# A change to a kernel

A Trainium2 kernel in raw Bass. Each change is traced through the code before it is run; then its result is given, and at the end why.

## The inputs

From the reference program:

~~~python
D_MODEL = 1024
BATCH = 1
SEQ = 1024
DEPTH = 1
DEC_BATCH = 8
DEC_SEQ = 1
PAST_LEN = 2048
PAGE_SIZE = 128
HEAD_DIM = 64
NSA_HEADS = 8
NSA_GROUPS = 2
HPG = NSA_HEADS // NSA_GROUPS
ROT_DIM = HEAD_DIM // 4
ROPE_THETA = 500000.0
CMP_BLK = 32
CMP_STRIDE = 16
CMP_HID = HEAD_DIM
SLC_BLK = 64
N_SEL = 16
WINDOW = 512
Q_BLK = 128
HG_HEADS = 4
HG_FDIM = 128
HG_IDIM = 128
HG_CHUNK = 64
D_FF = 2816
CONV_W = 3
EPS = 1e-6
NEG = -1e30
NSA_WIDTH = NSA_HEADS * HEAD_DIM
KV_WIDTH = NSA_GROUPS * HEAD_DIM
HG_FWIDTH = HG_HEADS * HG_FDIM
HG_IWIDTH = HG_HEADS * HG_IDIM
IN_SPLITS = (NSA_WIDTH, KV_WIDTH, KV_WIDTH, KV_WIDTH, KV_WIDTH, KV_WIDTH, KV_WIDTH, 3 * NSA_HEADS,
             HG_FWIDTH, HG_FWIDTH, HG_IWIDTH, HG_IWIDTH, D_MODEL, D_MODEL)
N_IN = sum(IN_SPLITS)
kernel_name = 'nsa_hgrn2_gated_hybrid_step'
~~~

The reference program's inputs, by name, type and shape:

~~~text
x_prompt: float32 [1, 1024, 1024]
x_sample: float32 [8, 1, 1024]
cache_cmp_k: float32 [1, 160, 128, 2, 64]
cache_cmp_v: float32 [1, 160, 128, 2, 64]
cache_slc_k: float32 [1, 160, 128, 2, 64]
cache_slc_v: float32 [1, 160, 128, 2, 64]
cache_win_k: float32 [1, 8, 512, 2, 64]
cache_win_v: float32 [1, 8, 512, 2, 64]
state_hgrn: float32 [1, 8, 4, 128, 128]
state_ffn_conv: float32 [1, 8, 2, 2816]
page_table: int32 [8, 16]
c_prompt: float32 [1, 1024]
c_sample: float32 [8, 1024]
ada_w: float32 [1, 1024, 6144]
ada_b: float32 [1, 6144]
norm_attn: float32 [1, 1024]
norm_ffn: float32 [1, 1024]
w_in: float32 [1, 1024, 5400]
q_gain: float32 [1, 64]
k_gain: float32 [1, 3, 64]
cmp_w1: float32 [1, 2, 2048, 64]
cmp_w2: float32 [1, 2, 64, 64]
cmp_pe: float32 [1, 2, 32, 64]
hg_lb: float32 [2, 512]
hg_norm: float32 [1, 128]
w_br_nsa: float32 [1, 512, 1024]
w_br_hg: float32 [1, 512, 1024]
w_out: float32 [1, 1024, 1024]
w_up: float32 [1, 1024, 5632]
conv_w: float32 [1, 3, 2816]
conv_b: float32 [1, 2816]
w_down: float32 [1, 2816, 1024]
~~~

## The kernel

This version passes the check below. Parts that the changes do not touch are left out, as marked.

~~~python
import math
import numpy as np
import concourse.bass as bass
import concourse.mybir as mybir
F32 = mybir.dt.float32
F32R = mybir.dt.float32r
BF16 = mybir.dt.bfloat16
I32 = mybir.dt.int32
U32 = mybir.dt.uint32
U8 = mybir.dt.uint8
ALU = mybir.AluOpType
ACT = mybir.ActivationFunctionType
AX = mybir.AxisListType
P = 128
D = 1024
KT = D // P
SEQ = 1024
NB = 8
TOK = SEQ + NB
TT = SEQ // P
CH = TOK // 3
HD = 64
NH = 8
NG = 2
HPG = NH // NG
# ... lines 26 to 36 left out
NS_S = PAST // SLC + 1
WIN = 512
HGH = 4
DFF = 2816
FT = DFF // P
# ... lines 42 to 47 left out
SH1, SC1, G1, SH2, SC2, G2 = (KT * i for i in range(6))
class Core:
    pass
class Unit:
    def __init__(self, kind, t, h, lo, n, last):
        self.kind, self.t, self.h, self.lo, self.n, self.last = kind, t, h, lo, n, last
def rows_of(t):
    return P if t < TT else NB
class Chain:
    def __init__(self, sem):
        self.sem, self.base, self.n, self.per = sem, 0, 0, None
    def link(self, eng, ins):
        self.n += 1
        ins.then_inc(self.sem, 1)
        eng.wait_ge(self.sem, self.base + self.n)
    def enter(self, i, per):
        self.before = self.base + self.n
# ... lines 65 to 71 left out
    add = np.zeros((P, 2, P), np.float32)
# ... lines 73 to 106 left out
def allocate(nc):
# ... lines 108 to 120 left out
    s.xT, s.xT_r = view(x, 0, KT, TOK), x_short(0, KT, TOK)
    s.hT = sb("hT", [P, KT, TOK], F32R)
    s.ring, s.ring_short = region("ring", 8192)
    s.work, s.work_short = region("work", 25904)
    s.ident = sb("ident", [P, P], F32)
    s.identb = sb("identb", [P, P], BF16)
    s.ones = sb("ones", [P, P], F32)
    s.add = sb("add", [P, 2, P], BF16)
# ... lines 129 to 132 left out
    s.mod = sb("mod", [P, 6 * KT, NB + 1], F32)
    s.A1 = sb("A1", [P, KT, NB + 1], F32)
    s.A2 = sb("A2", [P, KT, NB + 1], F32)
    s.cT = sb("cT", [P, KT, NB + 1], F32)
    s.eps = sb("eps", [P, 1], F32)
    s.gidx = sb("gidx", [P, NB], U32)
    s.psall = nc.alloc_psum_tensor("psall", [P, 8 * 512], F32)
    s.ps = [s.psall[:, 512 * i:512 * (i + 1)] for i in range(8)]
    s.stage_sems = []
    def sem(name):
        s.stage_sems.append(nc.alloc_semaphore(name))
        return s.stage_sems[-1]
    s.sem = sem
    s.dve_chain = Chain(nc.alloc_semaphore("dve_chain"))
    s.act_chain = Chain(nc.alloc_semaphore("act_chain"))
    s.pool_chain = Chain(nc.alloc_semaphore("pool_chain"))
# ... lines 149 to 159 left out
def wait(eng, sem, value):
    if not isinstance(value, int) or value > 0:
        eng.wait_ge(sem, value)
# ... lines 163 to 166 left out
def view(t, start, *shape):
    n = 1
    for x in shape:
        n *= x
    v = t[:, start:start + n]
    if len(shape) == 1:
        return v
    names = "abcd"[:len(shape)]
# ... lines 175 to 181 stand in the diff
    c_tm = view(s.work, 9472, D)
    add_f = view(s.work, 10496, 2, P)
    panel = [view(s.ring, 2048 * i, KT, 256) for i in range(4)]
    x_in, c_in = s.sem("m_x_in"), s.sem("m_c_in")
    loaded = [s.sem(f"m_loaded{i}") for i in range(4)]
    panel_used, tr_done = s.sem("m_panel_used"), s.sem("m_tr_done")
    evac_v, evac_a, ada_done = s.sem("m_evac_v"), s.sem("m_evac_a"), s.sem("m_ada_done")
    ready = s.sem("m_cT_ready")
    ada = T["ada_w"].rearrange("(k p) n -> p k n", p=P)
    NGRP = 2 * (TT + 1)
    PANELS = G1 * P // 256
    s.spilled = s.sem("m_spilled")
    with nc.Block() as block:
        @block.sync
        def _(sp):
            sp.dma_start(s.ident[:, :], T["c_ident"]).then_inc(c_in, 16)
            sp.dma_start(c_tm[0:1, :], T["c_prompt"]).then_inc(c_in, 16)
            sp.dma_start(c_tm[1:NB + 1, :], T["c_sample"]).then_inc(c_in, 16)
            for n in range(PANELS):
                wait(sp, panel_used, n - 3)
                sp.dma_start(panel[n % 4], ada[:, :, n * 256:(n + 1) * 256]).then_inc(loaded[n % 4], 16)
            sp.wait_ge(evac_v, 3 + TT + 1)
            sp.wait_ge(evac_a, TT + 1)
            sp.dma_start(T["x_spill"], s.xT[:, :, :]).then_inc(s.spilled, 16)
        @block.scalar
        def _(act):
# ... lines 208 to 218 left out
            act.dma_start(s.rope[0:NB, TT, :], T["c_rope"][SEQ:TOK]).then_inc(x_in, 16)
            act.dma_start(s.gain[:, 0, :], T["q_gain"].partition_broadcast(P).rearrange("p a d -> p (a d)")).then_inc(x_in, 16)
            act.dma_start(s.gain[:, 1:4, :], T["k_gain"][0].partition_broadcast(P)).then_inc(x_in, 16)
            for g in range(1, NGRP, 2):
                t, half = g // 2, g % 2
                n = rows_of(t)
                act.wait_ge(tr_done, 4 + g)
# ... lines 226 to 237 stand in the diff
            for g in range(NGRP):
                t, half = g // 2, g % 2
                n = rows_of(t)
                if g < 2:
                    pe.wait_ge(evac_v, 3)
                elif g >= 4:
                    if g % 2:
                        pe.wait_ge(evac_a, (g - 4) // 2 + 1)
                    else:
                        pe.wait_ge(evac_v, 3 + (g - 4) // 2 + 1)
                for j in range(4):
                    k = 4 * half + j
# ... lines 250 to 264 stand in the diff
        def _(v):
            ch = s.dve_chain
            v.memset(s.ones[:, :], 1.0)
            ch.link(v, v.memset(s.eps[:, :], EPS))
            v.wait_ge(tr_done, 1)
            v.tensor_copy(s.cT[:, :, :], view(s.ps[1], 0, KT, 9)).then_inc(ready, 1)
# ... lines 271 to 275 left out
            v.tensor_copy(s.vec[:, 0:73], s.ps[2][:, 0:73]).then_inc(evac_v, 1)
            v.tensor_copy(s.conv[:, :, :], view(s.ps[3], 0, 4, FT)).then_inc(evac_v, 1)
            v.wait_ge(evac_v, 2)
            v.nop().then_inc(evac_v, 1)
            for g in range(0, NGRP, 2):
# ... lines 281 to 283 left out
                v.tensor_copy(s.xT[:, 4 * half:4 * half + 4, t * P:t * P + n],
                              view(s.ps[2 + g % 4], 0, 4, P)[:, :, 0:n]).then_inc(evac_v, 1)
            v.wait_ge(ada_done, 1)
            finish_modulation(s, v, 0, G1, s.ps[0])
            scale_gain(s, v, s.A1, SC1, 48)
def finish_modulation(s, v, first, end, ps):
    n = end - first
    s.dve_chain.link(v, v.tensor_tensor(s.mod[:, first:end, :], view(ps, 0, n, 9),
                                        bc(s.vec[:, first:end].unsqueeze(2), (P, n, 9)), ALU.add))
def scale_gain(s, v, A, scale, gain):
# ... lines 294 to 375 stand in the diff
        home, short = (s.ring, s.work), (s.ring_short, s.work_short)
        self.raw = [view(home[g % 2], 4096, KT, w) for g, (_, w) in enumerate(self.groups)]
        self.hi, self.lo = ([short[g % 2](at, KT, w) for g, (_, w) in enumerate(self.groups)] for at in (0, 4096))
        self.loaded = [s.sem(f"t_w{i}") for i in range(4)]
        self.w_in = T["w_in"][0].rearrange("(k p) n -> p k n", p=P)
    def load(self, eng, g):
        c, w = self.groups[g]
        eng.dma_start(self.raw[g], self.w_in[:, :, c:c + w]).then_inc(self.loaded[g], 16)
# ... lines 384 to 390 stand in the diff
    F = 21576
    sq = [view(s.work, F + 512 * i, 512) for i in range(2)]
# ... lines 393 to 400 left out
    squared, summed, rstd_ready = s.sem("t_squared"), s.sem("t_summed"), s.sem("t_rstd")
# ... lines 402 to 405 left out
    with nc.Block() as block:
        @block.gpsimd
        def _(pool):
# ... lines 409 to 420 stand in the diff
                st = kn[u % 2]
                sp.wait_ge(normed, u + 1)
                sp.wait_ge(copied, u + 1)
                rows = slice(t * P, t * P + P)
# ... lines 425 to 446 left out
        def _(pe):
# ... lines 448 to 464 left out
            for u in range(UNITS):
                g, t = u // NT, u % NT
                n, w = rows_of(t), groups[g][1]
                if t == 0:
                    pe.wait_ge(split, g + 1)
                if u >= n_psum:
                    pe.wait_ge(act_free, u - n_psum + 1)
# ... lines 472 to 477 stand in the diff
                turn(u - 1)
        @block.scalar
        def _(act):
            ch = s.act_chain
            def evacuate(u):
# ... lines 483 to 485 left out
                cols = slice(t * P, t * P + n)
                if g == 0:
                    src = view(s.ps[6 + u % 2], 0, HPG, P)[:, :, 0:n]
                    act.activation(s.qT[:, :, cols], src, ACT.Copy).then_inc(turn_read, 1)
# ... lines 490 to 495 stand in the diff
                ps = s.ps[u % n_psum]
                act.wait_ge(mm, u + 1)
# ... lines 498 to 504 left out
                if u >= 2:
                    act.wait_ge(summed, u - 1)
                if g == 0:
                    act.activation(sq[u % 2][0:n, :], ps[0:n, :], ACT.Square).then_inc(squared, 1)
# ... lines 509 to 518 left out
                act.wait_ge(squared, u + 1)
# ... lines 520 to 523 left out
                act.wait_ge(summed, u + 1)
                st = stat[u % 2]
                ch.link(act, act.activation(st[0:n, 8:16], st[0:n, 0:8], ACT.Ln, bias=s.eps[0:n, 0:1],
                                            scale=1.0 / HD))
                act.activation(st[0:n, 16:24], st[0:n, 8:16], ACT.Exp, scale=-0.5).then_inc(rstd_ready, 1)
        @block.vector
        def _(v):
            ch = s.dve_chain
            for i in range(2):
                ch.link(v, v.memset(stat[i], 1.0))
            ch.link(v, v.tensor_scalar(s.gain[:, 0, :], s.gain[:, 0, :], SCALE, None, ALU.mult))
            def cut_weights(g):
# ... lines 536 to 547 stand in the diff
                    cut_weights(u // NT + 1)
                g, t = u // NT, u % NT
                n = rows_of(t)
                ps, st, sqt = s.ps[u % n_psum], stat[u % 2], sq[u % 2]
# ... lines 552 to 561 left out
                v.wait_ge(squared, u + 1)
                sums = st[0:n, 0:kinds * heads].rearrange("p (k h) -> p k h", k=kinds)
                v.tensor_reduce(sums, parts(sqt), AX.X, ALU.add).then_inc(summed, 1)
                v.wait_ge(rstd_ready, u + 1)
                shape = (n, kinds, heads, HD)
                rstd = st[0:n, 16:16 + kinds * heads].rearrange("p (k h) -> p k h", k=kinds).unsqueeze(3)
# ... lines 568 to 594 left out
def stage_compress(nc, s, T):
# ... lines 596 to 612 left out
    evac_a, evac_v = s.sem("c_evac_a"), s.sem("c_evac_v")
    lift, summed, gelu, placed = s.sem("c_lift"), s.sem("c_summed"), s.sem("c_gelu"), s.sem("c_placed")
# ... lines 615 to 639 left out
        def _(sp):
            for a in range(2):
                for r in range(2):
                    sp.dma_start(w1[:, a, :, r * HD:(r + 1) * HD],
                                 T["cmp_w1"][0, a, r * 1024:(r + 1) * 1024].rearrange("(e q) h -> q e h", q=P)
                                 ).then_inc(small, 16)
                sp.dma_start(w2[0:HD, a, :], T["cmp_w2"][0, 0]).then_inc(small, 16)
            sp.dma_start(pe_rows[0:32, :], T["cmp_pe"][0].rearrange("a (r q) d -> (a r) (q d)", q=2)).then_inc(small, 16)
            sp.dma_start(w2[0:HD, 2, :], T["cmp_w2"][0, 1]).then_inc(small, 16)
            sp.dma_start(sub, T["c_sub"]).then_inc(small, 16)
            sp.dma_start(pages.bitcast(I32), T["page_rows"]).then_inc(small, 16)
            for a, src in enumerate((T["p_ck"], T["p_cv"])):
                sp.dma_start(rows[a][0:NSUB_P].rearrange("p t c -> p (t c)"),
                             src[0, 0].rearrange("(n t) g d -> n (t g d)", t=CMP_STRIDE)).then_inc(prompt_in[a], 16)
        @block.gpsimd
        def _(pool):
            pool.wait_ge(idx_ready, 1)
            for b in range(NB):
                for a, src in enumerate((T["cache_cmp_k"], T["cache_cmp_v"])):
                    pool.wait_ge(turned, 4 * (2 * b + a) + 4)
                    pool.indirect_dma_start(
                        out=rows[a].rearrange("p t c -> p (t c)"), out_offset=None,
                        in_=src[0].rearrange("n (j t) g d -> (n j) (t g d)", t=CMP_STRIDE),
                        in_offset=bass.IndirectOffsetOnAxis(ap=s.gidx[:, b:b + 1], axis=0)).then_inc(rows_in[a], 16)
# ... lines 664 to 766 left out
    part = view(s.ring, 5120, 512)
# ... lines 768 to 814 left out
        def _(sp):
            sp.dma_start(cmp_add_f, T["c_cmp_add"]).then_inc(masks_in, 16)
            sp.dma_start(cmp_mul, T["c_cmp_mul"]).then_inc(masks_in, 16)
        @block.gpsimd
        def _(pool):
            for new, old in ((T["s_wk"], T["cache_win_k"]), (T["s_wv"], T["cache_win_v"])):
                pool.dma_start(new[0, :, 0:WIN - 1].rearrange("b t g d -> b (t g d)"),
                               old[0, :, 1:WIN].rearrange("b t g d -> b (t g d)")).then_inc(window_out, 16)
            pool.wait_ge(window_out, 32)
# ... lines 824 to 1023 left out
    turned, evac_v, evac_a = s.sem("d_turned"), s.sem("d_evac_v"), s.sem("d_evac_a")
# ... lines 1025 to 1031 left out
        def _(sp):
            sp.dma_start(gate, T["gate_rows"].rearrange("b (h c) -> (b h) c", c=3)).then_inc(small, 16)
            sp.dma_start(own, T["c_own"]).then_inc(small, 16)
            sp.dma_start(over[0:NC_S], T["c_over"]).then_inc(small, 16)
            sp.dma_start(lower, T["c_lower"]).then_inc(small, 16)
            sp.wait_ge(turned, 4 * NB)
            for b in range(NB):
                sp.dma_start(win_keys[b], T["cache_win_k"][0, b].rearrange("(p t) g d -> p t (g d)", t=4)).then_inc(wk_in, 16)
            sp.wait_ge(vals_used, NB)
            for b in range(NB):
                sp.dma_start(win_vals[b], T["cache_win_v"][0, b].rearrange("(p t) g d -> p t (g d)", t=4)).then_inc(wv_in, 16)
# ... lines 1043 to 1284 left out
def stage_hgrn(nc, s, T):
    kinds = (C_HQ, C_HF, C_HG)
    w_in = T["w_in"][0].rearrange("(k p) n -> p k n", p=P)
    raw = [view(s.ring, 2048 * i + 1024, KT, P) for i in range(2)]
    w_hi, w_lo = ([s.ring_short(2048 * i + at, KT, P) for i in range(2)] for at in (0, 1024))
# ... lines 1290 to 1293 left out
    S = view(s.ring, 7168, TT, P)
# ... lines 1295 to 1301 left out
    dec, dec_d, ssq, rstd, lnv = (st[:, 24 + 8 * i:32 + 8 * i] for i in range(5))
    od, sqd, lnd, rstd_d, part = (st[:, 64 + 8 * i:72 + 8 * i] for i in range(5))
    w_loaded = [s.sem(f"g_w{i}") for i in range(2)]
    cut, split = s.sem("g_cut"), s.sem("g_split")
# ... lines 1306 to 1313 left out
    rstd_ready, o_ready, o_scaled, o_turned, o_read = (s.sem(f"g_{n}") for n in ("rstd", "o", "o_scaled", "o_turned", "o_read"))
# ... lines 1315 to 1318 left out
    with nc.Block() as block:
        @block.sync
        def _(sp):
            sp.dma_start(kdT.bitcast(I32), T["c_levels"]).then_inc(masks_in, 16)
            for h in range(HGH):
                for i, c in enumerate(kinds):
                    j = 3 * h + i
                    wait(sp, projected, 3 * (j - 1))
                    sp.dma_start(raw[j % 2], w_in[:, :, c + h * P:c + (h + 1) * P]).then_inc(w_loaded[j % 2], 16)
# ... lines 1328 to 1334 left out
            def take_low(j):
                pool.wait_ge(cut, j + 1)
                low(pool, w_lo[j % 2], raw[j % 2], w_hi[j % 2]).then_inc(split, 1)
# ... lines 1338 to 1480 left out
        def _(v):
# ... lines 1482 to 1520 left out
            def attend(h, u):
# ... lines 1522 to 1558 left out
                if u == 3:
                    v.wait_ge(updates, h + 1)
                    wait(v, states_out, 32 * h)
                    src = view(s.psall, 6 * 512, TT, P)
# ... lines 1563 to 1596 left out
def stage_mix(nc, s, T):
# ... lines 1598 to 1602 left out
    raw = [view(t, at + 2048, 2, KT, P) for t, at in base]
    w_hi, w_lo = ([short(at + o, 2, KT, P) for short, at in ((s.ring_short, 0), (s.work_short, 16512))]
                  for o in (0, 2048))
    w_br = [view(t, at + 4096, 2, 4, P) for t, at in base]
    panel = [view(s.ring, 5120 + 1024 * i, KT, P) for i in range(2)]
    sig = [view(s.work, 21632 + 1032 * i, TOK) for i in range(2)]
    part = view(s.work, 23696, TOK)
    mix = view(s.work, 8256, KT * TOK)
    loaded = [s.sem(f"x_loaded{i}") for i in range(2)]
    panel_in = [s.sem(f"x_panel_in{i}") for i in range(2)]
    panel_used, ada_done, cut, split = s.sem("x_panel_used"), s.sem("x_ada_done"), s.sem("x_cut"), s.sem("x_split")
    free_a, free_v, product_done = s.sem("x_free_a"), s.sem("x_free_v"), s.sem("x_product")
    LATE = G1
    with nc.Block() as block:
# ... lines 1617 to 1642 left out
        def _(pool):
            with pool.Fori(0, KT // 2) as i:
                for h in range(2):
                    pool.wait_ge(cut, 2 * i + h + 1)
                    low(pool, w_lo[h], raw[h], w_hi[h]).then_inc(split, 1)
        @block.tensor
        def _(pe):
            def modulate(n, q):
                pe.wait_ge(panel_in[q % 2], 32 * n + 16 * (q // 2) + 16)
                for k in range(KT):
                    last = pe.matmul(s.ps[6][:, bass.ds((4 * n + q) * 9, 9)], panel[q % 2][:, k, :], s.cT[:, k, :],
                                     start=(k == 0), stop=(k == KT - 1))
                last.then_inc(panel_used, 1)
            with pe.Fori(0, KT // 2) as i:
                for h in range(2):
                    n = 2 * i + h
                    pe.wait_ge(split, n + 1)
                    for kind in range(4):
                        branch = kind // 2
                        for c in range(3):
# ... lines 1663 to 1669 left out
                            else:
                                src = s.oH if branch else s.oN
# ... lines 1672 to 1678 left out
        def _(act):
            act.sem_inc(free_a, 3)
            with act.Fori(0, KT // 2) as i:
                for h in range(2):
                    n = 2 * i + h
                    for branch in range(2):
                        act.wait_ge(free_v, 6 * n + (3 if branch else 1))
                        for c in range(3):
                            act.wait_ge(product_done, 12 * n + 6 * branch + c + 1)
                            act.activation(sig[branch][:, c * CH:(c + 1) * CH], s.ps[c][:, 0:CH],
                                           ACT.Sigmoid).then_inc(free_a, 1)
        @block.vector
        def _(v):
# ... lines 1692 to 1717 left out
            for h in range(2):
                body(KT - 2 + h, h, 0, False)
# ... lines 1720 to 1726 stand in the diff
    w_hi, w_lo = ([s.ring_short(2048 * i + at, KT, P) for i in range(2)] for at in (0, 1024))
    part = view(s.ring, 4096, NB)
    loaded = [s.sem(f"w_loaded{i}") for i in range(2)]
# ... lines 1730 to 1735 stand in the diff
            for n in range(2):
                sp.dma_start(raw[n], w[:, :, n * P:(n + 1) * P]).then_inc(loaded[n], 16)
            sp.dma_start(s.xT[:, :, :], T["x_spill"]).then_inc(x_in, 16)
            for n in range(2, KT):
                sp.wait_ge(made, 3 * (n - 1))
                sp.dma_start(raw[n % 2], w[:, :, n * P:(n + 1) * P]).then_inc(loaded[n % 2], 16)
        @block.gpsimd
        def _(pool):
            for n in range(KT):
                if n == 1:
                    for k in range(2, KT, 3):
                        pool.wait_ge(mix_cut, k + 1)
                        low(pool, mix_lo[:, k, :], mix[:, k, :], mix_hi[:, k, :]).then_inc(mix_ready_p, 1)
                pool.wait_ge(cut, n + 1)
                low(pool, w_lo[n % 2], raw[n % 2], w_hi[n % 2]).then_inc(split, 1)
        @block.tensor
# ... lines 1752 to 1759 stand in the diff
                            pe.wait_ge(mix_ready_p, (k + 1) // 3)
                        else:
                            pe.wait_ge(mix_ready, k + 1 - (k + 1) // 3)
                        for c in range(3):
                            cols = slice(c * CH, (c + 1) * CH)
                            last = product(pe, s.ps[c][:, 0:CH], (w_hi[0][:, k, :], w_lo[0][:, k, :]),
                                           (mix_hi[:, k, cols], mix_lo[:, k, cols]), k == 0, k == KT - 1)
                            if k == KT - 1:
# ... lines 1768 to 1781 stand in the diff
            def cut_weights(n):
                v.wait_ge(loaded[n % 2], 16 * (n // 2 + 1))
                high(v, w_hi[n % 2], raw[n % 2]).then_inc(cut, 1)
            cut_weights(0)
            cut_weights(1)
            for k in range(KT):
                if k % 3 != 2:
                    v.wait_ge(mix_cut, k + 1)
                    low(v, mix_lo[:, k, :], mix[:, k, :], mix_hi[:, k, :]).then_inc(mix_ready, 1)
# ... lines 1791 to 1797 stand in the diff
                    last = v.scalar_tensor_tensor(out=at, in0=ps[:, 0:m], scalar=s.mod[:, G1 + n, 0:1], in1=at,
                                                  op0=ALU.mult, op1=ALU.add)
                    if c < 2:
                        last.then_inc(added, 1)
                ch.link(v, v.tensor_tensor(part, ps[:, m:CH], s.mod[:, G1 + n, 1:NB + 1], ALU.mult))
                ch.link(v, v.tensor_tensor(s.xT[:, n, SEQ:TOK], s.xT[:, n, SEQ:TOK], part, ALU.add))
                v.nop().then_inc(added, 1)
                if n + 2 < KT:
                    cut_weights(n + 2)
class UpWeights:
    def __init__(self, s, T):
        self.raw = [view(s.ring, 4096 * f + 2048, 2, KT, P) for f in range(2)]
        self.split = [[s.ring_short(4096 * f + 2048 * i, 2, KT, P) for i in range(2)] for f in range(2)]
        self.rows = view(s.work, 19208, DFF)
        self.loaded, self.rows_in = [s.sem(f"f_up_in{i}") for i in range(2)], s.sem("f_rows_in")
        self.w_up = T["w_up"].rearrange("(k p) n -> p k n", p=P)
        self.state = T["state_ffn_conv"]
    def load(self, sp, f, h):
        for part in range(2):
            sp.dma_start(self.raw[h][:, part], self.w_up[:, :, bass.ds(part * DFF + f * P, P)]).then_inc(self.loaded[h], 16)
    def load_ahead(self, sp):
# ... lines 1819 to 1825 stand in the diff
    a = [view(s.work, 12384 + 2064 * i, 2, TOK) for i in range(2)]
    aH, aL = ([s.work_short(at + 2064 * i, 2, TOK) for i in range(2)] for at in (8256, 12384))
    u = view(s.work, 16512, SEQ + 2)
    y = view(s.work, 17540, TOK)
    tails = view(s.work, 18572, FT * (NB + 2))
    bufT = view(s.work, 18792, FT * 2 * NB)
    dec = view(s.work, 19144, KT, NB)
    rows = up_weights.rows
    raw_d = view(s.work, 19208 + 2048, 2, D)
    wd = [s.work_short(19208 + 2048 * i, 2, D) for i in range(2)]
    raw_u, wu, up_in, load_up = up_weights.raw, up_weights.split, up_weights.loaded, up_weights.load
    dn_in, up_cut, dn_cut = s.sem("f_dn_in"), s.sem("f_up_cut"), s.sem("f_dn_cut")
    up_split, dn_split, a_ready = s.sem("f_up_split"), s.sem("f_dn_split"), s.sem("f_a_ready")
    u_made, v_made, d_made, added = s.sem("f_u_made"), s.sem("f_v_made"), s.sem("f_d_made"), s.sem("f_added")
# ... lines 1840 to 1843 left out
    def groups(eng, body, per=None, ch=None):
# ... lines 1845 to 1853 left out
    with nc.Block() as block:
        @block.sync
        def _(sp):
# ... lines 1857 to 1862 stand in the diff
                    f = 2 * g + 2 + h
                    sp.wait_ge(v_made, 3 * (f - 1))
# ... lines 1865 to 1872 left out
        def _(pool):
            pool.dma_start(T["s_cf"][0, :, 0], T["state_ffn_conv"][0, :, 1]).then_inc(buf_out, 16)
            def low_up(f, h):
                pool.wait_ge(up_cut, f + 1)
                low(pool, wu[h][1], raw_u[h], wu[h][0]).then_inc(up_split, 1)
# ... lines 1878 to 1896 left out
        def _(pe):
            pe.sem_inc(d_made, 1)
            pe.wait_ge(up_weights.rows_in, 16)
# ... lines 1900 to 1904 left out
            def body(g, par, up, down):
                for h in range(2 if up else 0):
                    f = 2 * g + h
                    pe.wait_ge(up_split, f + 1)
                    for part, (read, made) in enumerate(((u_read, u_made), (v_read, v_made))):
                        pe.wait_ge(read, 3 * f + 1)
# ... lines 1911 to 1916 stand in the diff
                if down:
                    pe.wait_ge(dn_split, g)
                    pe.wait_ge(a_ready, 2 * g)
                    for n in range(KT):
                        for c in range(3):
                            cols = slice(c * CH, (c + 1) * CH)
                            pe.wait_ge(added, 24 * (g - 1) + 3 * n + c + 1)
# ... lines 1924 to 1928 left out
            pe.wait_ge(added, 24 * GR + 2)
# ... lines 1930 to 1935 left out
                    last.then_inc(turned, 1)
# ... lines 1937 to 1942 stand in the diff
                for h in range(2 if up else 0):
                    f = 2 * g + h
                    act.wait_ge(conv_v, f + 1)
                    for c in range(3):
                        m = CH if c < 2 else CH - NB
                        act.wait_ge(u_made, 3 * f + c + 1)
                        last = act.activation(u[:, 2 + c * CH:2 + c * CH + m], s.ps[c][:, 0:m], ACT.Copy)
# ... lines 1950 to 1955 left out
                    tap, bias = conv[:, bass.ds(2 * FT + f, 1)], conv[:, bass.ds(3 * FT + f, 1)]
                    act.wait_ge(v_read, 3 * f + 1)
                    act.activation(y[:, 0:SEQ], u[:, 2:SEQ + 2], ACT.Identity, scale=tap, bias=bias)
                    act.activation(y[:, SEQ:TOK], tails[:, bass.ds(10 * f + 2, NB)], ACT.Identity, scale=tap,
                                   bias=bias).then_inc(conv_a, 1)
# ... lines 1961 to 1964 left out
        def _(v):
# ... lines 1966 to 1971 stand in the diff
            v.wait_ge(copied, 1)
# ... lines 1973 to 1983 stand in the diff
                ch.link(v, v.scalar_tensor_tensor(out=y[:, 0:SEQ], in0=u[:, 1:SEQ + 1], scalar=taps[1],
# ... lines 1985 to 1987 left out
                yd = y[:, SEQ:TOK]
# ... lines 1989 to 1992 left out
            def hidden(f, h, par):
                whole, hi, lo = (t[par][:, h, :] for t in (a, aH, aL))
                v.wait_ge(silu_done, f + 1)
                for c in range(3):
                    cols = slice(c * CH, (c + 1) * CH)
                    v.wait_ge(v_made, 3 * f + c + 1)
# ... lines 1999 to 2005 left out
            def body(g, par, up, down, more=True):
                if up:
                    cut_up(2 * g + 1, 1, g + 1)
                if down:
                    v.wait_ge(dn_in, 16 * g)
                    v.wait_ge(d_made, 24 * (g - 1) + 1)
                    high(v, wd[0], raw_d).then_inc(dn_cut, 1)
# ... lines 2013 to 2018 left out
                if down:
                    for n in range(KT):
                        for c in range(3):
                            m = CH if c < 2 else CH - NB
                            ps = s.ps[6 + (3 * n + c) % 2]
                            v.wait_ge(d_made, 24 * (g - 1) + 3 * n + c + 2)
                            if c == 2:
                                ch.link(v, v.tensor_tensor(dec[:, n, :], dec[:, n, :], ps[:, m:CH], ALU.add))
                            at = x[:, n, c * CH:c * CH + m]
                            v.scalar_tensor_tensor(out=at, in0=ps[:, 0:m], scalar=s.mod[:, G2 + n, 0:1], in1=at,
# ... lines 2029 to 2035 stand in the diff
                body(2 * i + 1, 1, True, True)
# ... lines 2037 to 2041 left out
            v.wait_ge(added, 24 * GR + 2)
# ... lines 2043 to 2048 left out
def stage_output(nc, s, T):
# ... lines 2050 to 2052 left out
    with nc.Block() as block:
        @block.tensor
        def _(pe):
            for t in range(TT + 1):
                n = rows_of(t)
                for half in range(2):
                    g = 2 * t + half
                    wait(pe, done[half], t - 3)
                    for j in range(4):
                        last = pe.transpose(s.ps[g % 8][0:n, j * P:(j + 1) * P],
                                            s.xT[:, 4 * half + j, t * P:t * P + n], s.ident[:, :])
                    last.then_inc(turned, 1)
        def copy_half(eng, copy, half):
            for t in range(TT + 1):
                n = rows_of(t)
                eng.wait_ge(turned, 2 * t + half + 1)
                wait(eng, sent[t % 2], 16 * (t // 2))
                copy(y[t % 2][0:n, 512 * half:512 * (half + 1)], s.ps[(2 * t + half) % 8][0:n, :]).then_inc(done[half], 1)
        @block.vector
        def _(v):
            copy_half(v, v.tensor_copy, 0)
        @block.scalar
        def _(act):
            copy_half(act, lambda o, i: act.activation(o, i, ACT.Copy), 1)
        @block.sync
        def _(sp):
            for t in range(TT + 1):
                for half in range(2):
                    sp.wait_ge(done[half], t + 1)
                dst = T["y_prompt"][0, t * P:(t + 1) * P] if t < TT else T["y_sample"][:, 0]
                sp.dma_start(dst, y[t % 2][0:rows_of(t), :]).then_inc(sent[t % 2], 16)
            for b in range(2):
# ... lines 2085 to 2104 stand in the diff
        "norm_attn", "norm_ffn", "w_in", "q_gain", "k_gain", "cmp_w1", "cmp_w2", "cmp_pe", "hg_lb", "hg_norm",
        "w_br_nsa", "w_br_hg", "w_out", "w_up", "conv_w", "conv_b", "w_down"]
_OUTS = [("y_prompt", (1, SEQ, D)), ("y_sample", (NB, 1, D)),
# ... lines 2108 to 2117 left out
    arrays, T = {}, {}
# ... lines 2119 to 2122 left out
        T[name] = nc.dram_tensor(f"in_{name}", a.shape, mybir.dt.from_np(a.dtype), kind="ExternalInput").ap()
    for name, shape in _OUTS:
        T[name] = nc.dram_tensor(f"out_{name}", shape, F32, kind="ExternalOutput").ap()
# ... lines 2126 to 2135 left out
~~~

## The check

Each version is built for the chip and then run in the instruction-level simulator with its race detector on. The run must end, and the outputs must be finite and agree with the reference within bounds. A version can fail by a data race, a semaphore race, a deadlock, NaN or inf, wrong values, a read of memory that it has not written, or a refusal by the build. The simulator fills memory that was never written with NaN and refuses most reads of bytes that still belong to an earlier tile.

## Change 1, to the kernel above

~~~diff
--- before.py
+++ after.py
@@ -175,7 +175,64 @@
     return v.rearrange(f"p ({' '.join(names)}) -> p {' '.join(names)}", **dict(zip(names, shape)))
 def bc(ap, shape):
     return ap.to_broadcast(list(shape))
-def stage_modulation(nc, s, T):
+def high(eng, hi, src):
+    return eng.tensor_copy(hi, src)
+def low(eng, lo, src, hi):
+    return eng.tensor_tensor(lo, src, hi, ALU.subtract)
+def product(pe, out, w, x, first, last):
+    pe.matmul(out, w[0], x[0], start=first, stop=False)
+    pe.matmul(out, w[0], x[1], start=False, stop=False)
+    return pe.matmul(out, w[1], x[0], start=False, stop=last)
+class Norm:
+    def __init__(self, s, name, A, shift, t, lo, sq, logs, rstd, banks):
+        self.s, self.A, self.shift, self.t, self.lo = s, A, shift, t, lo
+        self.sq, self.logs, self.rstd, self.banks = sq, logs, rstd, banks
+        self.squared, self.summed, self.rstd_ready = (s.sem(f"{name}_{x}") for x in ("squared", "summed", "rstd"))
+        self.scaled, self.hi_ready, self.ready = (s.sem(f"{name}_{x}") for x in ("scaled", "hi", "ready"))
+    def square(self, act, k):
+        wait(act, self.summed, k - 1)
+        act.activation(self.sq[k % 2], self.s.xT[:, k, :], ACT.Square).then_inc(self.squared, 1)
+    def sum(self, pe, k):
+        pe.wait_ge(self.squared, k + 1)
+        for c in range(3):
+            last = pe.matmul(self.s.ps[self.banks[c]][:, 0:CH], self.s.ones[:, :], self.sq[k % 2][:, c * CH:(c + 1) * CH],
+                             start=(k == 0), stop=(k == KT - 1))
+        last.then_inc(self.summed, 1)
+    def root(self, act):
+        s = self.s
+        act.wait_ge(self.summed, KT)
+        for c in range(3):
+            last = act.activation(self.logs[:, c * CH:(c + 1) * CH], s.ps[self.banks[c]][:, 0:CH], ACT.Ln,
+                                  bias=s.eps[:, 0:1], scale=1.0 / D)
+        s.act_chain.link(act, last)
+        act.activation(self.rstd, self.logs, ACT.Exp, scale=-0.5).then_inc(self.rstd_ready, 1)
+        act.wait_ge(self.rstd_ready, 1)
+    def take_high(self, act):
+        s = self.s
+        for k in range(KT):
+            act.wait_ge(self.scaled, k + 1)
+            act.activation(s.hT[:, k, 0:SEQ], self.t[:, k, 0:SEQ], ACT.Identity,
+                           bias=s.mod[:, self.shift + k, 0:1]).then_inc(self.hi_ready, 1)
+    def scale_and_take_low(self, v):
+        s, ch, t = self.s, self.s.dve_chain, self.t
+        dec = slice(SEQ, TOK)
+        part = self.logs[:, 0:KT * NB].rearrange("p (k b) -> p k b", b=NB)
+        ch.link(v, v.tensor_tensor(part, s.xT[:, :, dec], self.A[:, :, 1:NB + 1], ALU.mult))
+        ch.link(v, v.tensor_tensor(part, part, bc(self.rstd[:, dec].unsqueeze(1), (P, KT, NB)), ALU.mult))
+        ch.link(v, v.tensor_tensor(t[:, :, dec], part, s.mod[:, self.shift:self.shift + KT, 1:NB + 1], ALU.add))
+        ch.link(v, high(v, s.hT[:, :, dec], t[:, :, dec]))
+        ch.link(v, low(v, self.lo[:, :, dec], t[:, :, dec], s.hT[:, :, dec]))
+        def take_low(k):
+            v.wait_ge(self.hi_ready, k + 1)
+            v.scalar_tensor_tensor(out=self.lo[:, k, 0:SEQ], in0=t[:, k, 0:SEQ], scalar=s.mod[:, self.shift + k, 0:1],
+                                   in1=s.hT[:, k, 0:SEQ], op0=ALU.add, op1=ALU.subtract).then_inc(self.ready, 1)
+        for k in range(KT):
+            v.scalar_tensor_tensor(out=t[:, k, 0:SEQ], in0=s.xT[:, k, 0:SEQ], scalar=self.A[:, k, 0:1],
+                                   in1=self.rstd[:, 0:SEQ], op0=ALU.mult, op1=ALU.mult).then_inc(self.scaled, 1)
+            if k >= 1:
+                take_low(k - 1)
+        take_low(KT - 1)
+def stage_modulation(nc, s, T, norm, projections):
     x_tm = view(s.work, 0, TT + 1, D)
     rows = view(s.work, 9216, P)
     crow = view(s.work, 9344, P)
@@ -226,12 +283,28 @@
                 act.activation(s.xT[:, 4 * half:4 * half + 4, t * P:t * P + n],
                                view(s.ps[2 + g % 4], 0, 4, P)[:, :, 0:n], ACT.Copy).then_inc(evac_a, 1)
             act.wait_ge(x_in, 224)
+            act.wait_ge(evac_v, 3 + TT + 1)
+            act.wait_ge(evac_a, TT + 1)
+            for k in range(KT):
+                norm.square(act, k)
+            norm.root(act)
         @block.tensor
         def _(pe):
             pe.wait_ge(c_in, 48)
             for k in range(KT):
                 last = pe.transpose(s.ps[1][:, 9 * k:9 * k + 9], c_tm[0:9, k * P:(k + 1) * P], s.ident[0:9, 0:9])
             last.then_inc(tr_done, 1)
+            def modulate(n):
+                pe.wait_ge(loaded[n % 4], 16 * (n // 4 + 1))
+                for h in range(2):
+                    for k in range(KT):
+                        last = pe.matmul(s.ps[0][:, (2 * n + h) * 9:(2 * n + h + 1) * 9],
+                                         panel[n % 4][:, k, h * P:(h + 1) * P], s.cT[:, k, :],
+                                         start=(k == 0), stop=(k == KT - 1))
+                last.then_inc(panel_used, 1)
+            pe.wait_ge(ready, 1)
+            for n in range(2):
+                modulate(n)
             pe.wait_ge(x_in, 224)
             pe.transpose(s.ps[2][:, 0:73], rows[0:73, :], s.ident[0:73, 0:73]).then_inc(tr_done, 1)
             pe.transpose(s.ps[3][:, 0:88], crow[0:88, :], s.ident[0:88, 0:88]).then_inc(tr_done, 1)
@@ -250,15 +323,12 @@
                     last = pe.transpose(s.ps[2 + g % 4][:, j * P:j * P + n], x_tm[0:n, t, k * P:(k + 1) * P],
                                         s.ident[0:n, 0:n])
                 last.then_inc(tr_done, 1)
-            pe.wait_ge(ready, 1)
-            for n in range(PANELS):
-                pe.wait_ge(loaded[n % 4], 16 * (n // 4 + 1))
-                for h in range(2):
-                    for k in range(KT):
-                        last = pe.matmul(s.ps[0][:, (2 * n + h) * 9:(2 * n + h + 1) * 9],
-                                         panel[n % 4][:, k, h * P:(h + 1) * P], s.cT[:, k, :],
-                                         start=(k == 0), stop=(k == KT - 1))
-                last.then_inc(panel_used, 1)
+            for n in range(2, 5):
+                modulate(n)
+            for k in range(KT):
+                norm.sum(pe, k)
+            for n in range(5, PANELS):
+                modulate(n)
             pe.wait_ge(panel_used, PANELS)
             pe.sem_inc(ada_done, 1)
         @block.vector
@@ -294,82 +364,6 @@
     ch = s.dve_chain
     ch.link(v, v.tensor_scalar(A[:, :, :], s.mod[:, scale:scale + KT, :], 1.0, None, ALU.add))
     ch.link(v, v.tensor_tensor(A[:, :, :], A[:, :, :], bc(s.vec[:, gain:gain + KT].unsqueeze(2), (P, KT, 9)), ALU.mult))
-def high(eng, hi, src):
-    return eng.tensor_copy(hi, src)
-def low(eng, lo, src, hi):
-    return eng.tensor_tensor(lo, src, hi, ALU.subtract)
-def product(pe, out, w, x, first, last):
-    pe.matmul(out, w[0], x[0], start=first, stop=False)
-    pe.matmul(out, w[0], x[1], start=False, stop=False)
-    return pe.matmul(out, w[1], x[0], start=False, stop=last)
-def stage_norm(nc, s, name, A, shift, hi, lo, lo_r, load_ahead, spilled=None):
-    sq = [view(s.work, 8256 + 1032 * i, TOK) for i in range(2)]
-    lnv = view(s.work, 10320, TOK)
-    rstd = view(s.work, 11352, TOK)
-    tmp = view(s.work, 12384, KT, NB)
-    squared, summed, used = s.sem(f"{name}_squared"), s.sem(f"{name}_summed"), s.sem(f"{name}_used")
-    rstd_ready, scaled, shifted = s.sem(f"{name}_rstd"), s.sem(f"{name}_scaled"), s.sem(f"{name}_shifted")
-    cut = s.sem(f"{name}_cut")
-    h = lo
-    with nc.Block() as block:
-        @block.sync
-        def _(sp):
-            load_ahead(sp)
-        @block.scalar
-        def _(act):
-            ch = s.act_chain
-            for k in range(KT):
-                if k >= 2:
-                    act.wait_ge(used, k - 1)
-                act.activation(sq[k % 2], s.xT[:, k, :], ACT.Square).then_inc(squared, 1)
-            act.wait_ge(summed, 1)
-            for c in range(3):
-                last = act.activation(lnv[:, c * CH:(c + 1) * CH], s.ps[c][:, 0:CH], ACT.Ln,
-                                      bias=s.eps[:, 0:1], scale=1.0 / D)
-            ch.link(act, last)
-            act.activation(rstd, lnv, ACT.Exp, scale=-0.5).then_inc(rstd_ready, 1)
-            for k in range(KT):
-                act.wait_ge(scaled, k + 1)
-                act.activation(h[:, k, 0:SEQ], h[:, k, 0:SEQ], ACT.Identity,
-                               bias=s.mod[:, shift + k, 0:1]).then_inc(shifted, 1)
-            act.wait_ge(shifted, KT)
-        @block.tensor
-        def _(pe):
-            for k in range(KT):
-                pe.wait_ge(squared, k + 1)
-                for c in range(3):
-                    last = pe.matmul(s.ps[c][:, 0:CH], s.ones[:, :], sq[k % 2][:, c * CH:(c + 1) * CH],
-                                     start=(k == 0), stop=(k == KT - 1))
-                last.then_inc(used, 1)
-            pe.wait_ge(used, KT)
-            pe.sem_inc(summed, 1)
-        @block.vector
-        def _(v):
-            ch = s.dve_chain
-            def split(k):
-                v.wait_ge(shifted, k + 1)
-                high(v, hi[:, k, :], lo[:, k, :]).then_inc(cut, 1)
-                v.wait_ge(cut, k + 1)
-                if k % 3:
-                    ch.link(v, low(v, lo_r[:, k, :], lo[:, k, :], hi[:, k, :]))
-            v.wait_ge(rstd_ready, 1)
-            if spilled:
-                v.wait_ge(spilled, 16)
-            ch.link(v, v.tensor_tensor(tmp, s.xT[:, :, SEQ:TOK], A[:, :, 1:NB + 1], ALU.mult))
-            ch.link(v, v.tensor_tensor(tmp, tmp, bc(rstd[:, SEQ:TOK].unsqueeze(1), (P, KT, NB)), ALU.mult))
-            ch.link(v, v.tensor_tensor(h[:, :, SEQ:TOK], tmp, s.mod[:, shift:shift + KT, 1:NB + 1], ALU.add))
-            for k in range(KT):
-                v.scalar_tensor_tensor(out=h[:, k, 0:SEQ], in0=s.xT[:, k, 0:SEQ], scalar=A[:, k, 0:1],
-                                       in1=rstd[:, 0:SEQ], op0=ALU.mult, op1=ALU.mult).then_inc(scaled, 1)
-                if k >= 1:
-                    split(k - 1)
-            split(KT - 1)
-        @block.gpsimd
-        def _(pool):
-            ch = s.pool_chain
-            for k in range(0, KT, 3):
-                pool.wait_ge(cut, k + 1)
-                ch.link(pool, low(pool, lo_r[:, k, :], lo[:, k, :], hi[:, k, :]))
 class TokenMajorWeights:
     def __init__(self, s, T):
         self.groups = ((C_Q, 512), (C_KC, 384), (C_VS, 408), (C_HI, 512))
@@ -384,7 +378,7 @@
     def load_ahead(self, sp):
         self.load(sp, 0)
         self.load(sp, 1)
-def stage_token_major(nc, s, T, weights):
+def stage_token_major(nc, s, T, weights, norm):
     groups, raw, w_hi, w_lo, w_loaded = weights.groups, weights.raw, weights.hi, weights.lo, weights.loaded
     cut, split = s.sem("t_cut"), s.sem("t_split")
     w_in = T["w_in"][0].rearrange("(k p) n -> p k n", p=P)
@@ -409,12 +403,15 @@
             def take_low(g):
                 pool.wait_ge(cut, g + 1)
                 low(pool, w_lo[g], raw[g], w_hi[g]).then_inc(split, 1)
+            take_low(0)
+            take_low(1)
             for g in (2, 3):
                 pool.wait_ge(mm, (g - 1) * NT)
                 weights.load(pool, g)
                 take_low(g)
         @block.sync
         def _(sp):
+            weights.load_ahead(sp)
             for u in range(NT, 3 * NT):
                 g, t = u // NT, u % NT
                 n = rows_of(t)
@@ -472,6 +469,8 @@
                     pe.wait_ge(dve_free, u - n_psum + 1)
                 cols = slice(t * P, t * P + n)
                 for k in range(KT):
+                    if u == 0:
+                        pe.wait_ge(norm.ready, k + 1)
                     last = product(pe, s.ps[u % n_psum][0:n, 0:w], (s.hT[:, k, cols], s.xT_r[:, k, cols]),
                                    (w_hi[g][:, k, :], w_lo[g][:, k, :]), k == 0, k == KT - 1)
                 last.then_inc(mm, 1)
@@ -490,6 +489,7 @@
                 else:
                     dst = s.ksT if g == 1 else s.kwT
                     act.activation(dst[:, cols], s.ps[6 + u % 2][:, 0:n], ACT.Copy).then_inc(turn_read, 1)
+            norm.take_high(act)
             for u in range(UNITS):
                 g, t = u // NT, u % NT
                 n = rows_of(t)
@@ -536,12 +536,9 @@
                 v.wait_ge(w_loaded[g], 16)
                 high(v, w_hi[g], raw[g]).then_inc(cut, 1)
             cut_weights(0)
-            v.wait_ge(cut, 1)
-            low(v, w_lo[0], raw[0], w_hi[0]).then_inc(split, 1)
+            v.wait_ge(s.spilled, 16)
+            norm.scale_and_take_low(v)
             cut_weights(1)
-            v.wait_ge(split, 1)
-            v.wait_ge(cut, 2)
-            low(v, w_lo[1], raw[1], w_hi[1]).then_inc(split, 1)
             for u in range(3 * NT):
                 if u in (NT + 6, 2 * NT + 6):
                     v.wait_ge(mm, (u // NT) * NT)
@@ -1720,7 +1717,7 @@
             v.wait_ge(ada_done, 1)
             finish_modulation(s, v, LATE, 6 * KT, s.ps[6])
             scale_gain(s, v, s.A2, SC2, 56)
-def stage_out_projection(nc, s, T):
+def stage_out_projection(nc, s, T, norm):
     w = T["w_out"].rearrange("(k p) n -> p k n", p=P)
     mix, mix_hi, mix_lo = view(s.work, 8256, KT, TOK), s.work_short(16512, KT, TOK), s.work_short(8256, KT, TOK)
     raw = [view(s.ring, 2048 * i + 1024, KT, P) for i in range(2)]
@@ -1730,6 +1727,7 @@
     x_in, cut, split = s.sem("w_x_in"), s.sem("w_cut"), s.sem("w_split")
     mix_ready, mix_cut, made, added = s.sem("w_mix_ready"), s.sem("w_mix_cut"), s.sem("w_made"), s.sem("w_added")
     mix_ready_p = s.sem("w_mix_ready_p")
+    BANKS = 5
     with nc.Block() as block:
         @block.sync
         def _(sp):
@@ -1752,8 +1750,6 @@
         def _(pe):
             for n in range(KT):
                 pe.wait_ge(split, n + 1)
-                if n >= 2:
-                    pe.wait_ge(added, 3 * (n - 1))
                 if n == 0:
                     for k in range(KT):
                         if k % 3 == 2:
@@ -1768,14 +1764,22 @@
                                 last.then_inc(made, 1)
                 for c in range(3 if n else 0):
                     cols = slice(c * CH, (c + 1) * CH)
+                    wait(pe, added, 3 * n + c - BANKS + 1)
                     for k in range(KT):
-                        last = product(pe, s.ps[3 * (n % 2) + c][:, 0:CH], (w_hi[n % 2][:, k, :], w_lo[n % 2][:, k, :]),
+                        last = product(pe, s.ps[(3 * n + c) % BANKS][:, 0:CH], (w_hi[n % 2][:, k, :], w_lo[n % 2][:, k, :]),
                                        (mix_hi[:, k, cols], mix_lo[:, k, cols]), k == 0, k == KT - 1)
                     last.then_inc(made, 1)
+                if n >= 1:
+                    norm.sum(pe, n - 1)
+            norm.sum(pe, KT - 1)
         @block.scalar
         def _(act):
             for k in range(KT):
                 act.activation(mix_hi[:, k, :], mix[:, k, :], ACT.Copy).then_inc(mix_cut, 1)
+            for n in range(KT):
+                act.wait_ge(added, 3 * n + 3)
+                norm.square(act, n)
+            norm.root(act)
         @block.vector
         def _(v):
             ch = s.dve_chain
@@ -1791,7 +1795,7 @@
             v.wait_ge(x_in, 16)
             for n in range(KT):
                 for c in range(3):
-                    ps = s.ps[3 * (n % 2) + c]
+                    ps = s.ps[(3 * n + c) % BANKS]
                     v.wait_ge(made, 3 * n + c + 1)
                     m = CH if c < 2 else CH - NB
                     at = s.xT[:, n, c * CH:c * CH + m]
@@ -1819,7 +1823,7 @@
         sp.dma_start(self.rows[0:2 * NB, :], self.state[0].rearrange("b j f -> (b j) f")).then_inc(self.rows_in, 16)
         self.load(sp, 0, 0)
         self.load(sp, 1, 1)
-def stage_ffn(nc, s, T, up_weights):
+def stage_ffn(nc, s, T, up_weights, norm):
     GR = FT // 2
     w_dn = T["w_down"].rearrange("(g e p) n -> p (g e) n", e=2, p=P)
     hi, lo = s.hT, s.work_short(0, KT, TOK)
@@ -1857,6 +1861,7 @@
             def load_down(g):
                 sp.wait_ge(d_made, 24 * g + 1)
                 sp.dma_start(raw_d, w_dn[:, bass.ds(2 * g, 2), :]).then_inc(dn_in, 16)
+            up_weights.load_ahead(sp)
             sp.wait_ge(copied, 1)
             with sp.Fori(0, GR - 1) as g:
                 for h in range(2):
@@ -1911,6 +1916,8 @@
                         for c in range(3):
                             cols = slice(c * CH, (c + 1) * CH)
                             for k in range(KT):
+                                if isinstance(f, int) and f == part == c == 0:
+                                    pe.wait_ge(norm.ready, k + 1)
                                 last = product(pe, s.ps[3 * part + c][:, 0:CH], [w[:, part, k, :] for w in wu[h]],
                                                (hi[:, k, cols], lo[:, k, cols]), k == 0, k == KT - 1)
                             last.then_inc(made, 1)
@@ -1937,6 +1944,7 @@
         @block.scalar
         def _(act):
             ch = s.act_chain
+            norm.take_high(act)
             act.wait_ge(copied, 1)
             act.sem_inc(u_read, 1)
             def body(g, par, up, down):
@@ -1966,6 +1974,13 @@
             ch = s.dve_chain
             ch.link(v, v.memset(u[:, 0:2], 0.0))
             v.memset(dec, 0.0)
+            def cut_up(f, h, times):
+                v.wait_ge(up_in[h], 32 * times)
+                if not (isinstance(f, int) and f < 2):
+                    v.wait_ge(v_made, 3 * (f - 1))
+                high(v, wu[h][0], raw_u[h]).then_inc(up_cut, 1)
+            norm.scale_and_take_low(v)
+            cut_up(0, 0, 1)
             v.wait_ge(turned, 1)
             v.tensor_copy(bufT.rearrange("p (f j b) -> p f j b", j=2, b=NB),
                           view(s.ps[6], 0, FT, NB, 2).rearrange("p f b j -> p f j b")).then_inc(copied, 1)
@@ -1973,11 +1988,6 @@
             v.sem_inc(v_read, 1)
             v.sem_inc(conv_v, 1)
             v.sem_inc(added, 2)
-            def cut_up(f, h, times):
-                v.wait_ge(up_in[h], 32 * times)
-                if not (isinstance(f, int) and f < 2):
-                    v.wait_ge(v_made, 3 * (f - 1))
-                high(v, wu[h][0], raw_u[h]).then_inc(up_cut, 1)
             def convolve(f):
                 v.wait_ge(conv_a, f + 1)
                 taps = [conv[:, bass.ds(j * FT + f, 1)] for j in range(2)]
@@ -2029,7 +2039,6 @@
                                                    op0=ALU.mult, op1=ALU.add).then_inc(added, 1)
                 if up:
                     hidden(2 * g + 1, 1, par)
-            cut_up(0, 0, 1)
             body(0, 0, True, False)
             with v.Fori(0, GR // 2 - 1) as i:
                 ch.enter(i, 2 * (8 + KT))
@@ -2085,20 +2094,22 @@
                 sp.wait_ge(sent[b], 16 * len(range(b, TT + 1, 2)))
 def program(nc, T):
     s = allocate(nc)
-    stage_modulation(nc, s, T)
     projections = TokenMajorWeights(s, T)
-    stage_norm(nc, s, "n1", s.A1, SH1, s.hT, s.xT, s.xT_r, projections.load_ahead, s.spilled)
-    stage_token_major(nc, s, T, projections)
+    norm = Norm(s, "n1", s.A1, SH1, s.xT, s.xT_r, [view(s.work, 10760 + 1032 * i, TOK) for i in range(2)],
+                view(s.work, 12824, TOK), view(s.work, 13856, TOK), (1, 6, 7))
+    stage_modulation(nc, s, T, norm, projections)
+    stage_token_major(nc, s, T, projections, norm)
     stage_compress(nc, s, T)
     stage_prompt_attention(nc, s, T)
     recycle(nc, s)
     stage_decode_attention(nc, s, T)
     stage_hgrn(nc, s, T)
     stage_mix(nc, s, T)
-    stage_out_projection(nc, s, T)
-    up = UpWeights(s, T)
-    stage_norm(nc, s, "n2", s.A2, SH2, s.hT, view(s.work, 0, KT, TOK), s.work_short(0, KT, TOK), up.load_ahead)
-    stage_ffn(nc, s, T, up)
+    norm = Norm(s, "n2", s.A2, SH2, view(s.work, 0, KT, TOK), s.work_short(0, KT, TOK),
+                [view(s.ring, 4104 + 1032 * i, TOK) for i in range(2)], view(s.ring, 6168, TOK),
+                view(s.work, 24768, TOK), (5, 6, 7))
+    stage_out_projection(nc, s, T, norm)
+    stage_ffn(nc, s, T, UpWeights(s, T), norm)
     stage_output(nc, s, T)
 _INS = ["x_prompt", "x_sample", "cache_cmp_k", "cache_cmp_v", "cache_slc_k", "cache_slc_v", "cache_win_k",
         "cache_win_v", "state_hgrn", "state_ffn_conv", "page_table", "c_prompt", "c_sample", "ada_w", "ada_b",
~~~

### Trace

1. The diff, hunk by hunk.
- `high`, `low`, `product` move up. Class `Norm` is new: semaphores squared, summed, rstd, scaled, hi, ready; buffers `sq`, `logs`, `rstd`; three banks.
- `stage_modulation`, scalar: squares and root are added. PE: `modulate(n)` is split as 0..1, 2..4, 5..7 with the sums between.
- `stage_norm` is removed.
- `stage_token_major`: pool takes lows 0 and 1, sp calls `load_ahead`, PE waits `norm.ready`, scalar runs `take_high`, vector runs `scale_and_take_low`.
- `stage_out_projection`: five rotating banks, a new `added` wait, sums, squares and root.
- `stage_ffn`: sp calls `load_ahead`, PE waits `norm.ready`, scalar runs `take_high`, vector runs `scale_and_take_low`; `cut_up` moves up.
- `program`: two `Norm` objects with their addresses.

2. First norm, space in the modulation block. `x_tm` is work 0..9216, `rows` 9216..9344, `crow` 9344..9472, `c_tm` 9472..10496, `add_f` 10496..10752. The new `sq` is 10760..12824, `logs` 12824..13856, `rstd` 13856..14888. They are disjoint.

3. Banks 1, 6, 7 there. Bank 1 holds the transposes of c, read by `v.tensor_copy(s.cT..., view(s.ps[1], 0, KT, 9)).then_inc(ready, 1)`. PE passes `pe.wait_ge(ready, 1)` before any sum, which orders that reader. Printed transposes use banks 2..5 and the modulation bank 0.

4. Who writes `s.ones` and `s.eps` before the sums and the Ln? Both memsets precede the `ready` increment on VectorE, and the PSUM page calls that queue strict FIFO; scalar is behind `evac_v` 12. `evac_v` reaches 3 + 9 = 12, and `evac_a` reaches 9, so the squares read a full `xT`.

5. Sum and square counts. Square 0 and square 1 wait for nothing, square 2 waits for `summed` 1, square 7 for `summed` 6; buffer k % 2 was read by sum k-2. Sum k waits `squared` k+1. `root` waits 8.
Panels: G1 = 16, so PANELS = 8. The load of panel 4 waits `panel_used` 1, that of panel 7 waits 4; five calls of `modulate` come before the sums. No cycle appears.

6. Token-major stage. Vector waits `s.spilled` 16 before overwriting `xT` in place, which closes the spill read. `rstd` was waited for by scalar (`act.wait_ge(self.rstd_ready, 1)`) within the previous block.
k = 0: scale writes t, `scaled` 1; scalar writes hT, `hi_ready` 1; vector writes `lo` over the same elements, `ready` 1. k = 7 ends at 8 in each. PE waits `ready` k+1 in unit 0, and the decode columns were linked before the first scale.

7. Weights of that stage. Group 1 raw is work 4096..7168 and its hi lies at 0..3072, clear of `logs` and `rstd`. Pool waits `cut` 1 and 2 and gives `split` 1 and 2, then loads group 2 after `mm` 9. Vector cuts group 2 at u = 15, when pool has passed `take_low(1)`. Writers of other parts of work in the hidden lines 393 to 400 cannot be judged.

8. Output projection, PSUM rotation. Tile j = 3n + c uses bank j % 5. Before it, PE waits `added` j - 4: j = 5 waits 1, j = 23 waits 19. The count after tile j-5 is j-4, so the former reader is done. For c = 2 the `nop` follows two linked instructions, so their completion is already waited for. The norm's banks 5, 6, 7 are outside 0..4.

9. Order of sums there. After n = 1 PE waits `squared` 1, which needs `added` 3, which needs `made` 3; all come from tiles already issued. After n = 7 it handles sums 6 and 7. Nothing waits in a circle.

10. Space in the projection block. Ring: weights 0..4096, `part` 4096..4104, `sq` 4104..6168, `logs` 6168..7200. Work: mix buffers 8256..24768, `rstd` 24768..25800, inside 25904. These are disjoint while the block runs.

11. Do these survive into `stage_ffn`? `rstd` at work 24768 does: `raw_d` ends at 21256 + 2048 = 23304 and `rows` at 22024. `sq` is no longer needed. But `logs` still is: `scale_and_take_low` has `part = self.logs[:, 0:KT * NB]`, so `part` is ring 6168..6232, and the vector engine writes and reads it in the FFN block.

12. Who else uses those bytes in that block? `UpWeights` gives `self.raw = [view(s.ring, 4096 * f + 2048, 2, KT, P) for f in range(2)]`, so raw[1] is ring 6144..8192. `load(sp, 1, 1)` sends part 0 to ring 6144..7168, which contains 6168..6232. Both use `view(s.ring, ...)`, so the units agree.

13. Is there an order between them? sp issues `up_weights.load_ahead(sp)` ahead of `sp.wait_ge(copied, 1)`, and the printed `load` has no wait. On vector, the memsets and then `norm.scale_and_take_low(v)` come first; that method waits for no `loaded` semaphore. The first `up_in` wait is in `cut_up(0, 0, 1)`, afterwards, and that is for raw[0].
So the DMA's write of raw[1] is unordered against three steps: the write of `part` by `tensor_tensor(part, xT, A)`, its in-place multiply by `rstd`, and the add that reads it. SBUF engine ports and DMA ports run separately, and the DMA page gives ordering only through the completion semaphore. This holds on every schedule.

14. Could the removed code have hidden the same clash? The old scratch `tmp` was work 12384, and the ring was free for `load_ahead`. The clash arises with `logs` placed in the ring.

15. Remaining places in the FFN. `norm.ready` is waited for k+1 at f = part = c = 0; later tiles follow. Vector needs `turned`, which PE gives after `rows_in`; sp's load of the rows precedes both. `cut_up` keeps its waits. `t` and `lo` at work 0..8256 end where `aH` begins.

16. Weighing. The modulation, token-major and projection blocks hold on the printed lines. The FFN block has a certain unordered overlap: ring 6168..6232 written by VectorE as scratch and by the DMA of the up weights for f = 1. Wrong decode inputs or wrong weights could follow, yet the race detector would be expected to report the overlap first. The forecast is a data race.

Verdict before the run: it fails with a data race (chance of passing: 4 in 100).

### Result

The version failed with a data race.

~~~text
RaceCondition: Single-core race (core 0)
WRITE(ring) without proper synchronization with prior op READ(ring) which is DVE instruction #1430, but this WRITE is only synchronized with DVE instructions through #1425. The current op is SDMA packets on HWDGE queue of SP (qSPDynamicHW) engines 0,1,2,3,4,5,6,7,8,9,10,11,12,13,14,15 (#193 on engine 0).
Prior Instruction I-14981 : DVE TensorTensor wait:S[dve_chain]>=472 out=[dt.float32@work_set+1024:[[25904, 128], [1032, 8], [1, 8]]] in=[dt.float32@ring_set+6168:[[8192, 128], [1, 64]], dt.float32@mod_set+217:[[432, 128], [9, 8], [1, 8]]] op=AluOpType.add  update:S[dve_chain]++1
Current Instruction I-12953 :  SP DMACopy out=[dt.float32@ring_set+6144:[[8192, 128], [128, 8], [1, 128]]] in=[dt.float32@in_w_up_set+128:[[5632, 128], [720896, 8], [1, 128]]] queue=qSPDynamicHW mode=Copy oob_is_err=True cce_op=AluOpType.bypass single_packet=False ant_dge_precooked=True  update:S[f_up_in1]+=16
~~~

## Trying a fix

Steps 11 to 13 found this: DVE #1430 reads `part` at ring+6168 while the SP DMACopy writes ring+6144 for `f_up_in1`. Swapping `logs` and `sq` puts `part` at ring 4104, outside both raw buffers, and leaves the early load alone.

~~~diff
--- before.py
+++ after.py
@@ -2107,5 +2107,5 @@
     stage_mix(nc, s, T)
     norm = Norm(s, "n2", s.A2, SH2, view(s.work, 0, KT, TOK), s.work_short(0, KT, TOK),
-                [view(s.ring, 4104 + 1032 * i, TOK) for i in range(2)], view(s.ring, 6168, TOK),
+                [view(s.ring, 5136 + 1032 * i, TOK) for i in range(2)], view(s.ring, 4104, TOK),
                 view(s.work, 24768, TOK), (5, 6, 7))
     stage_out_projection(nc, s, T, norm)
~~~

`logs` becomes ring 4104..5136 and `sq` 5136..7200, the same total. The up loads write 2048..4096 and 6144..8192, so they miss `part` at 4104..4168. `sq` is dead once the projection block ends. Ring 4096..6144 is first written by `cut_up` for f = 1, later on VectorE and after the linked read. The remaining risk is a second fault later in the FFN block, or a hidden user of work 24768..25800 there. Chance of passing: 87 in 100.

The patched version passed the check.

The run confirms that the swap leaves no reported race and no second fault that the check can see; the patched version was not run on a chip. It cures the fault, adds no wait and gives up no part of the change, the early load included. In the forecast, "Ring 4096..6144 is first written by `cut_up`" is false: `part` itself writes 4104..4168 first, and `cut_up` for f = 1 is the next printed writer.

## Why change 1 failed

The rule that decides the case is the message's: a write needs order after an earlier read of the same bytes. The DMA page of the Trainium skill agrees that such order comes from a semaphore wait before the DMA is issued. Before the change, separate places protected these lines, since `tmp` lay in work while the load filled the ring. A chip would be exposed too, since the SBUF page says that DMA and engine ports are separate; the DMA can replace `part` before it is read, or the scratch can spoil the weights.

The trace in hindsight. The forecast was right, for the right cause. Steps 11 to 13 decided it, and they hold. Step 13 lists three accesses; the message names the last, the add.

Step 13's "This holds on every schedule" is true of the missing order; the bytes are spoilt only when the DMA lands before or between the accesses, or when the scratch is written over weights that have landed.

Step 7 left work bytes of the token-major stage open because lines 393 to 400 are left out. The patched version keeps the "n1" `logs` at work 12824 and `rstd` at work 13856, and its pass raises no complaint about either in the simulator. Step 16's wrong values were not seen in a run.

To carry over. When scratch is moved into a buffer that a prefetch DMA of the same block fills, list each scratch view still live in the block, aliases such as a slice of `logs` included, and compare its range with the DMA's destination. Where they overlap, the DMA must be ordered after the last use of the scratch, or the scratch after the last use of the DMA's data, or one of the two must move.
